# Gated three-branch token mixer layer followed by a squared-ReLU MLP

A Trainium2 kernel in Tile, and a series of changes to it. Each change is traced through the code, then its result is given.

The layer normalises its input, runs three mixing branches, gates and projects them, and ends with `mlp`, which the changes concern. `mlp` walks a list of up runs and down passes; each step multiplies one set of seven weight combinations by seven input combinations on TensorE, into seven PSUM tiles whose banks rotate by `(7 * r + j + 4) % 8`, with the eighth bank spare for the `rstd` generator. Weights pass through `raw`, `wsum` and `wsp`, which load, combine and split them, while ScalarE and VectorE evacuate the products and square the hidden units, which DMAs store to `self.rd`. Work keyed by step number sits in `todo`, and the deferred accumulator sums sit in `ends`, drained by `fold`. Most pools have one slot per tag, so a tile waits until every access to the previous holder is finished, and the `InOrder` wrappers keep each instruction issued through them behind the one traced just before it on its engine.

## The inputs

The reference program's inputs, by name, type and shape:

~~~text
x: float32 [1, 1024, 1024]
mem: float32 [1, 256, 1024]
norm_mix_g: float32 [1, 1024]
w_in: float32 [1, 1024, 6664]
b_igate: float32 [1, 4]
b_fgate: float32 [1, 4]
conv_w: float32 [1, 4, 1024]
conv_b: float32 [1, 1024]
m_norm_g: float32 [1, 1024]
dq_norm_g: float32 [1, 64]
dk_norm_g: float32 [1, 64]
lam_q1: float32 [1, 64]
lam_k1: float32 [1, 64]
lam_q2: float32 [1, 64]
lam_k2: float32 [1, 64]
subln_g: float32 [1, 128]
cq_norm_g: float32 [1, 128]
ck_norm_g: float32 [1, 128]
mem_norm_g: float32 [1, 1024]
w_mem_kv: float32 [1, 1024, 1536]
w_gate: float32 [1, 1024, 3072]
b_gate: float32 [1, 3072]
w_proj_m: float32 [1, 1024, 1024]
w_proj_d: float32 [1, 1024, 1024]
w_proj_c: float32 [1, 1024, 1024]
w_out: float32 [1, 1024, 1024]
norm_mlp_g: float32 [1, 1024]
w_up: float32 [1, 1024, 4096]
w_down: float32 [1, 4096, 1024]
~~~

## The kernel

This version passes the check below. Parts that the changes do not touch are left out, as marked.

~~~python
import math
from contextlib import ExitStack, contextmanager
import numpy as np
import concourse.bass as bass
import concourse.tile as tile
from concourse import mybir
from concourse.masks import make_identity
F32 = mybir.dt.float32
F32R = mybir.dt.float32r
AF = mybir.ActivationFunctionType
ALU = mybir.AluOpType
AX = mybir.AxisListType
PSUM = bass.MemoryType.PSUM
P = 128
D = 1024
S = 1024
NT = 8
NK = 8
EPS = 1e-6
NEG = -1.0e30
LAM_INIT = 0.8 - 0.6 * math.exp(-0.3 * 0)
R_MIX, R_MEM, R_MLP, R_MN, R_CB, R_CW, R_BG = 0, 8, 16, 24, 32, 40, 72
R_SUB, R_CQ, R_CK, R_DQ, R_DK, R_END = 96, 97, 98, 99, 100, 101
def f32(ap):
    return ap.bitcast(F32)
class Banks:
    def __init__(self, enter, name):
        self.pools = [enter(name=f"{name}{i}", bufs=1, space=PSUM) for i in range(8)]
    def tile(self, shape, dt, tag, name):
        return self.pools[int(tag[-1])].tile(shape, dt, tag=tag, name=name)
class Ring:
    def __init__(self, pools):
        self.pools, self.i = pools, -1
    def tile(self, *a, **k):
        self.i += 1
        return self.pools[self.i % len(self.pools)].tile(*a, **k)
class InOrder:
    def __init__(self, tc, eng):
        self.tc, self.eng = tc, eng
    def __getattr__(self, n):
        f = getattr(self.eng, n)
        def g(*a, **k):
            return self.tc.keep_in_program_order(f(*a, **k))
        return g
class Layer:
    def __init__(self, tc, a, out):
        self.tc, self.nc, self.a, self.out = tc, tc.nc, a, out
        self.V, self.A = tc.nc.vector, tc.nc.scalar
        self.n = 0
    def name(self, s):
        self.n += 1
        return f"{s}_{self.n}"
    pinned, defer = False, None
    nmm, kmm = 0, 2
    def pin(self, ins):
        if self.pinned:
            self.tc.keep_in_program_order(ins)
    def mm(self, out, l, r, start, stop):
        self.pin(self.nc.tensor.matmul(out, l, r, start=start, stop=stop))
    def transpose(self, out, x):
        self.pin(self.nc.tensor.transpose(out, x, self.ident))
    def other_tile(self):
        return self.pmm.tile([P, 512], F32, tag=f"mm{1 - self.nmm}", name=self.name("pr"))
    def po_tile(self):
        return self.ptp.tile([P, 512], F32, tag="tp", name=self.name("po"))
    def split2(self, hi, lo, src):
        self.A.copy(hi, src)
        low = lambda: self.V.tensor_sub(lo, src, f32(hi))
        if self.defer is None:
            low()
        else:
            self.defer.append(low)
# ... lines 73 to 80 left out
    def mm3(self, out, l, r, first, last):
        mm = self.mm
        mm(out, l[0], r[0], start=first, stop=False)
        mm(out, l[0], r[1], start=False, stop=False)
        mm(out, l[1], r[0], start=False, stop=last)
    @contextmanager
    def rings(self, *spec):
        with ExitStack() as c:
            yield [
                Ring([c.enter_context(self.tc.tile_pool(name=f"{n}{i}", bufs=1)) for i in range(k)]) for n, k in spec
            ]
    def rsqrt_mean(self, r, ss, width, n):
        g = self.nc.gpsimd
        g.tensor_scalar(r, ss, 1.0 / width, EPS, op0=ALU.mult, op1=ALU.add)
        g.tensor_tensor(out=r, in0=r, in1=self.mhalf[:, 0:n], op=ALU.pow)
    def load_w(self, src, n, kper):
# ... lines 97 to 99 left out
        for k0 in range(0, nk, kper):
            raw = self.rp.tile([P, kper * n], F32, tag="raw", name=self.name("raw"))
            nc.sync.dma_start(raw.rearrange("p (k n) -> p k n", k=kper), src[:, k0 : k0 + kper, :])
            t = self.wp.tile([P, 2, kper * n], F32R, tag="w", name=self.name("w"))
# ... lines 104 to 107 left out
    def mm_tile(self, n=512):
        self.nmm = (self.nmm + 1) % self.kmm
        return self.pmm.tile([P, 512], F32, tag=f"mm{self.nmm}", name=self.name("mm"))[:, 0:n]
    def tp_tile(self):
        return self.ptp.tile([P, 512], F32, tag="tp", name=self.name("tp"))
    def sc_tile(self):
        return self.psc.tile([P, 1024], F32, tag="sc", name=self.name("sc"))
# ... lines 115 to 137 left out
    def consts(self, tmp):
        nc, cp, a = self.nc, self.cp, self.a
        self.ident = cp.tile([P, P], F32, name="ident")
        make_identity(nc, self.ident)
        self.mhalf = cp.tile([P, 32], F32, name="mhalf")
        nc.gpsimd.memset(self.mhalf, -0.5)
        raw = tmp.tile([P, P], F32, name="vraw")
# ... lines 145 to 148 left out
        self.vec = cp.tile([P, P], F32, name="vec")
        nc.vector.tensor_copy(self.vec, ps[:, 0:P])
        v = self.vec
        self.dv = cp.tile([P, 40], F32, name="dv")
# ... lines 153 to 169 left out
        lv = tmp.tile([P, 256], F32, name="lamv")
        nc.sync.dma_start(lv, a["lamv"].partition_broadcast(P))
        pr = tmp.tile([P, 128], F32, name="lamp")
# ... lines 173 to 180 left out
    def norm_rows(self, src, r1, scr):
        nc = self.nc
        nc.scalar.activation(scr, src, AF.Square, accum_out=r1)
        self.rsqrt_mean(r1, r1, D, 1)
        nc.vector.tensor_scalar_mul(src, src, r1)
    def mem_kv(self, pool, tmp, xs):
        nc, a = self.nc, self.a
        memT = tmp.tile([P, NK, 2, 256], F32R, tag="memT", name="memT")
# ... lines 189 to 200 left out
        self.mkT = pool.tile([P, 4, 2, 256], F32R, name="mkT")
        self.mv = pool.tile([P, 2, 2, D], F32R, name="mv")
# ... lines 203 to 210 left out
        for t in range(2):
            ps = proj(w, t)
            kr = tmp.tile([P, 512], F32, tag="kr", name=self.name("kr"))
            nc.scalar.copy(kr, ps)
            scr = tmp.tile([P, D], F32, tag="sq", name=self.name("scr"))
            nc.scalar.activation(scr[:, 0:512], ps, AF.Square)
            r4 = tmp.tile([P, 4], F32, tag="r4", name=self.name("r4"))
# ... lines 218 to 233 left out
    def phase_x(self, kv, tmp):
        nc, a = self.nc, self.a
        def load(src, tag):
            x = tmp.tile([P, D], F32, tag=tag, name=self.name(tag))
            nc.sync.dma_start(x, src)
            return x
        def norm(x):
            r = tmp.tile([P, 1], F32, tag="r1", name=self.name("r1"))
            scr = tmp.tile([P, D], F32, tag="sq", name=self.name("scr"))
            self.norm_rows(x, r, scr)
# ... lines 244 to 249 left out
        def half(hf):
            for x in xs[4 * hf : 4 * hf + 4]:
                norm(x)
            for k in range(NK):
                if k % 2 == 0:
                    sc = self.sc_tile()
                ps = sc[:, k % 2 * 512 : k % 2 * 512 + 512]
                for i in range(4):
                    self.transpose(ps[:, i * P : (i + 1) * P], xs[4 * hf + i][:, k * P : (k + 1) * P])
                s = slice(hf * 512, (hf + 1) * 512)
                self.split(self.hT[:, k, 0, s], self.hT[:, k, 1, s], ps, self.vec[:, R_MIX + k : R_MIX + k + 1])
# ... lines 261 to 265 left out
    def store_y(self, b, kt, hf, y):
        self.nc.sync.dma_start(self.yd[b][kt, :, hf * 512 : (hf + 1) * 512], y)
    def branch_c(self, pool):
        nc, a = self.nc, self.a
        V = nc.vector
# ... lines 271 to 273 left out
        def stream():
            for t in range(NT):
# ... lines 276 to 281 left out
                qr = pool.tile([P, 512], F32, tag="qr", name=self.name("cqr"))
                nc.scalar.copy(qr, ps)
                scr = pool.tile([P, 512], F32, tag="cscr", name=self.name("cscr"))
                nc.scalar.activation(scr, ps, AF.Square)
                r4 = pool.tile([P, 4], F32, tag="cr4", name=self.name("cr4"))
# ... lines 287 to 293 left out
        def turn(t):
# ... lines 295 to 297 left out
            qT = pool.tile([P, 2, 512], F32R, tag="cqT", name=self.name("cqT"))
            self.split(qT[:, 0], qT[:, 1], pt, self.gc)
            Q[t].append(qT)
        def scores(t):
# ... lines 302 to 308 left out
            mx = pool.tile([P, 12], F32, tag="cmx", name=self.name("cmx"))
            V.tensor_reduce(mx[:, 0:4], sc.rearrange("p (h m) -> p h m", h=4), axis=AX.X, op=ALU.max)
            V.scalar_tensor_tensor(out=mx[:, 4:8], in0=mx[:, 0:4], scalar=-1.0, in1=r4, op0=ALU.mult, op1=ALU.mult)
            pe = pool.tile([P, D], F32, tag="cpe", name=self.name("cpe"))
# ... lines 313 to 323 left out
        def ptr(hf, h, j):
# ... lines 325 to 328 left out
            t = pool.tile([P, 2, 512], F32R, tag="cpT", name=self.name("cpT"))
            self.split(t[:, 0], t[:, 1], pt)
            pT[hf, h, j] = t
        def values(hf, h, v):
# ... lines 333 to 339 left out
            y = pool.tile([P, 512], F32, tag="y", name=self.name("yc"))
# ... lines 341 to 359 left out
    def gate_fetch(self, n):
        if n < 12 * NK and n not in self.graw:
            g, k = divmod(n, NK)
            r = self.grp.tile([P, 512], F32, tag="raw", name=self.name("raw"))
            self.nc.sync.dma_start(r.rearrange("p (k n) -> p k n", k=2), self.a["wgate"][g][:, k : k + 2, :])
            self.graw[n], self.graw[n + 1] = r[:, 0:256], r[:, 256:512]
    def gate_load(self):
# ... lines 367 to 373 left out
        t = self.gwp.tile([P, 2, 256], F32R, tag="w", name=self.name("w"))
# ... lines 375 to 377 left out
    def gate_steps(self, runs):
# ... lines 379 to 381 left out
        for run in runs:
            for r in range(run):
# ... lines 384 to 386 left out
                for q in range(4):
# ... lines 388 to 399 left out
                    t = self.gpool.tile([P, 512], F32, tag="gt", name=self.name("gt"))
# ... lines 401 to 413 left out
    def m_gates(self, pool, gi, gf):
        nc = self.nc
        V = nc.vector
        W = 32
        def tl(n):
            return pool.tile([W, P], F32, name=n)
# ... lines 420 to 441 left out
        two = pool.tile([W, 2], F32, name="g_two")
        V.tensor_copy(two[:, 0:1], ca[:, P - 1 : P])
        V.tensor_copy(two[:, 1:2], b[:, P - 1 : P])
        dr = nc.dram_tensor("g_dr", (W, 2), F32).ap()
        nc.sync.dma_start(dr, two)
        am = pool.tile([4, 8, 2], F32, name="g_am")
        nc.sync.dma_start(am, dr.rearrange("(t h) c -> h t c", h=4))
        am2 = pool.tile([4, 2, 8], F32, name="g_am2")
        V.tensor_copy(am2[:, 0], am[:, :, 0])
        V.tensor_copy(am2[:, 1], am[:, :, 1])
        m = pool.tile([4, 9], F32, name="g_m")
        V.memset(m, 0.0)
        V.tensor_tensor_scan(m[:, 1:9], am2[:, 0], am2[:, 1], 0.0, op0=ALU.max, op1=ALU.add)
        dm = nc.dram_tensor("g_dm", (8, 4), F32).ap()
        nc.sync.dma_start(dm.rearrange("t h -> h t"), m[:, 0:8])
        mp = pool.tile([W, 4], F32, name="g_mp")
# ... lines 458 to 468 left out
        self.dng = nc.dram_tensor("g_dng", (W, P), F32).ap()
        self.dwi = nc.dram_tensor("g_dwi", (W, P), F32).ap()
        dd = nc.dram_tensor("g_dd", (1, W), F32).ap()
# ... lines 472 to 474 left out
        self.decay = pool.tile([P, W], F32, name="g_dec")
        nc.sync.dma_start(self.decay, dd[0].partition_broadcast(P))
        self.bwa = (b, ws, aa)
    def m_gates2(self, pool):
        W = 32
        ps2 = self.tp_tile()
        for j, t in enumerate(self.bwa):
            self.pin(self.nc.tensor.transpose(ps2[:, j * W : (j + 1) * W], t, self.ident[0:W, 0:W]))
        self.gcol = pool.tile([P, 3 * W], F32, name="g_col")
        self.nc.vector.tensor_copy(self.gcol, ps2[:, 0 : 3 * W])
    def branch_m(self, pool, gp, tail):
        nc, a = self.nc, self.a
        V, G = nc.vector, nc.gpsimd
        W = 32
        self.pinned = True
        gi = gp.tile([P, W], F32, name="gi")
        gf = gp.tile([P, W], F32, name="gf")
        gb = gp.tile([P, 8], F32, name="gbias")
        nc.sync.dma_start(gb, a["gbias"].partition_broadcast(P))
        va = [gp.tile([P, 2, 258], F32R, name=f"va{t}") for t in range(8)]
# ... lines 495 to 500 left out
        def pieces():
            while src:
                d, hd, s, n = src.pop(0)
                d[hd] = []
                for k in range(0, NK, 2):
                    raw = self.rp.tile([P, 528], F32, tag="raw", name=self.name("raw"))
                    nc.sync.dma_start(raw[:, 0 : 2 * n].rearrange("p (k n) -> p k n", k=2), s[:, k : k + 2, :])
                    for i in range(2):
                        t = self.wp.tile([P, 2, 264], F32R, tag="w", name=self.name("w"))
# ... lines 510 to 515 left out
        H = {}
# ... lines 517 to 539 left out
        def conv(hd, hf, j, ps):
            h = H[hd, hf]
            x = pool.tile([P, 515], F32, tag="pre", name=self.name("pre"))
# ... lines 543 to 549 left out
            c = pool.tile([P, 512], F32, tag="cv", name=self.name("cv"))
# ... lines 551 to 556 left out
            th = pool.tile([P, 512], F32, tag="cth", name=self.name("cth"))
# ... lines 558 to 561 left out
            t = pool.tile([P, 2, 512], F32R, tag=("qh", "kh")[j], name=self.name(("qh", "kh")[j]))
# ... lines 563 to 567 left out
        def inter(hd, hf):
            h = H[hd, hf]
            wib = pool.tile([P, 512], F32, tag="wib", name=self.name("wib"))
# ... lines 571 to 575 left out
            qp = pool.tile([P, 2, 512], F32R, tag="qp", name=self.name("qp"))
            self.split(qp[:, 0], qp[:, 1], wib, 0.25 * 128.0**-0.5)
            h["qp"] = qp
        def krows(hd, hf):
# ... lines 580 to 584 left out
            ks = pool.tile([P, 2, 512], F32R, tag="ks", name=self.name("ks"))
# ... lines 586 to 590 left out
        def decays(hd, hf):
            h = H[hd, hf]
            ngb = pool.tile([P, 512], F32, tag="ngb", name=self.name("ngb"))
# ... lines 594 to 606 left out
        def scores(hd, hf):
# ... lines 608 to 614 left out
            pT = pool.tile([P, 2, 512], F32R, tag="mpT", name=self.name("mpT"))
            self.split(pT[:, 0], pT[:, 1], ngb)
            h["pT"] = pT
        def chunk(hd, hf, i):
            h = H[hd, hf]
            t = hf * 4 + i
            if i == 0:
                h["hS"] = pool.tile([P, 4, 256], F32, tag="hS", name=self.name("hS"))
                h["ss"] = pool.tile([P, 8], F32, tag="hss", name=self.name("hss"))
# ... lines 624 to 635 left out
            if t < NT - 1:
                Cn = pool.tile([P, 258], F32, tag="C", name=self.name("C"))
# ... lines 638 to 643 left out
                Ch = pool.tile([P, 2, 258], F32R, tag="Ch", name=self.name("Ch"))
                self.split(Ch[:, 0], Ch[:, 1], Cn)
                H["C"], H["Ch"] = Cn, Ch
            den = pool.tile([P, 1], F32, tag="den", name=self.name("den"))
# ... lines 648 to 651 left out
            scr = pool.tile([P, 256], F32, tag="mscr", name=self.name("mscr"))
# ... lines 653 to 655 left out
        def final(hd, hf, m):
# ... lines 657 to 668 left out
            y = pool.tile([P, 512], F32, tag="y", name=self.name("ym"))
# ... lines 670 to 672 left out
        def ogate(hd, hf, ps):
            t_ = pool.tile([P, 512], F32, tag="tho", name=self.name("tho"))
            nc.scalar.activation(t_, ps, AF.Tanh, scale=0.5)
            H[hd, hf]["tho"].append(t_)
# ... lines 677 to 698 left out
        def more(hd):
            src.extend([(wqk, hd, a["wmqk"][hd], 256), (wv, hd, a["wmv"][hd], 256), (wo, hd, a["wmo"][hd], 256)])
# ... lines 701 to 706 left out
        B = [64, 128] + [160 + 64 * i for i in range(6)]
# ... lines 708 to 744 left out
    def d_weights(self):
        raw = {}
        def load(hd, k):
            r = self.rp.tile([P, 768], F32, tag="raw", name=self.name("raw"))
            self.nc.sync.dma_start(r.rearrange("p (k n) -> p k n", k=2), self.a["wd"][hd][:, k : k + 2, :])
            raw[hd, k], raw[hd, k + 1] = r[:, 0:384], r[:, 384:768]
        self.dw = {}
        for hd in range(8):
            self.dw[hd] = []
            for k in range(NK):
# ... lines 755 to 760 left out
                t = self.wp.tile([P, 2, 384], F32R, tag="w", name=self.name("w"))
# ... lines 762 to 764 left out
    def d_gemm(self, pool, kv):
        nc = self.nc
        V, A = self.V, self.A
        self.after, self.prep = [], []
        def turns(raws, rr, vh):
            qT = pool.tile([P, 2, 512], F32R, tag="dq", name=self.name("dq"))
            kd = pool.tile([P, 2, 512], F32R, tag="dk", name=self.name("dk"))
            kl = pool.tile([P, 2, 512], F32R, tag="dkl", name=self.name("dkl"))
            def turn(c):
                pt = self.other_tile()
                for i in range(4):
                    self.transpose(pt[:, i * P : (i + 1) * P], raws[i][:, c].rearrange("p a d -> p (a d)"))
                return pt
            def q_(c):
                lo = slice(64 - c * 64, 128 - c * 64)
                pt = turn(c)
# ... lines 781 to 784 left out
            def scale():
                for i in range(4):
                    k_ = raws[i][:, 2:4].rearrange("p c a d -> p c (a d)")
                    V.tensor_mul(k_, k_, rr[:, i, 2:4].unsqueeze(2).broadcast_to([P, 2, P]))
            def k_(c):
                pt = turn(2 + c)
                A.copy(kd[:, c], pt)
                V.tensor_sub(kl[:, c], pt, f32(kd[:, c]))
                if c == 1:
                    kv.append((qT, kd, kl, vh, rr))
            none = lambda: None
            return [(lambda: q_(0), none), (lambda: q_(1), scale), (lambda: k_(0), none), (lambda: k_(1), none)]
        def evict(ps, i, raws, vh, rr):
            v = pool.tile([P, 2, P], F32R, tag="dv", name=self.name("dv"))
            self.split2(v[:, 0], v[:, 1], ps[:, 256:384])
            rw = pool.tile([P, 4, 2, 64], F32, tag="draw", name=self.name("draw"))
            A.copy(rw, ps[:, 0:256].rearrange("p (a d) -> p a d", a=4).unsqueeze(2).broadcast_to([P, 4, 2, 64]))
            scr = pool.tile([P, 256], F32, tag="dscr", name=self.name("dscr"))
# ... lines 803 to 805 left out
            def rest():
                V.tensor_reduce(rr[:, i], scr.rearrange("p (a d) -> p a d", a=4), axis=AX.X, op=ALU.add)
                if i == 3:
                    rl = rr.rearrange("p a b -> p (a b)")
                    self.rsqrt_mean(rl, rl, 64, 16)
                    self.prep = turns(raws, rr, vh)
            self.after.append(rest)
        for j in range(16):
            hd, hf = divmod(j, 2)
            w = self.dw[hd]
            rr = pool.tile([P, 4, 4], F32, tag="drr", name=self.name("drr"))
# ... lines 817 to 826 left out
    def branch_d(self, pool, dw):
        nc = self.nc
        self.pinned = True
        V, A = self.V, self.A = InOrder(self.tc, nc.vector), InOrder(self.tc, nc.scalar)
# ... lines 831 to 833 left out
        NS = 64
        def fill(n):
            for _ in range(n):
                if next(gemm, None) is None and self.gdone < 288:
                    next(gates)
        def after():
            while self.after:
                self.after.pop(0)()
# ... lines 842 to 848 left out
        def lows():
            d, self.defer = self.defer, None
            for f in d:
                f()
        def scores(s, c):
# ... lines 854 to 857 left out
            if c == 0:
                info[s] = [
                    [pool.tile([P, D], F32, tag=f"dpe{q}", name=self.name("dpe")) for q in range(2)],
                    pool.tile([P, 8], F32, tag="dst", name=self.name("dst")),
# ... lines 862 to 865 left out
            for h2 in range(hf + 1):
                w_ = 512 if h2 < hf else (i + 1) * P
                o = sc[:, h2 * 512 : h2 * 512 + w_]
                self.mm(o, q_, kv[hd * 2 + h2][1][:, c, 0:w_], start=True, stop=False)
                self.mm(o, q_, kv[hd * 2 + h2][2][:, c, 0:w_], start=False, stop=True)
            V.tensor_tensor_reduce(
                out=sc[:, 0:n], in0=sc[:, 0:n], in1=self.tmask[:, D - n : D], scale=1.0, scalar=-3.0e38,
                op0=ALU.add, op1=ALU.max, accum_out=t8[:, c : c + 1],
            )
            V.scalar_tensor_tensor(
                out=t8[:, 2 + c : 3 + c], in0=t8[:, c : c + 1], scalar=-1.0, in1=rr[:, i, c : c + 1],
                op0=ALU.mult, op1=ALU.mult,
            )
            def exp():
                A.activation(
                    pe[c][:, 0:n], sc[:, 0:n], AF.Exp, bias=t8[:, 2 + c : 3 + c], scale=rr[:, i, c : c + 1],
                    accum_out=t8[:, 4 + c : 5 + c],
                )
            return exp
        def combine(s):
            n = (s % 8 + 1) * P
            pe, t8 = info[s]
            V.reciprocal(t8[:, 6:8], t8[:, 4:6])
            V.scalar_tensor_tensor(
                out=t8[:, 7:8], in0=t8[:, 7:8], scalar=t8[:, 4:5], in1=self.nlam, op0=ALU.mult, op1=ALU.mult
            )
            V.scalar_tensor_tensor(
                out=pe[0][:, 0:n], in0=pe[1][:, 0:n], scalar=t8[:, 7:8], in1=pe[0][:, 0:n], op0=ALU.mult, op1=ALU.add
            )
        def turn(s, h2):
# ... lines 896 to 901 left out
            aT = pool.tile([P, 2, 512], F32R, tag="daT", name=self.name("daT"))
# ... lines 903 to 908 left out
        def values(s):
# ... lines 910 to 914 left out
            for h2 in range(hf + 1):
# ... lines 916 to 918 left out
                for j in range(nb):
                    s_ = slice(j * P, (j + 1) * P)
                    last = h2 == hf and j == nb - 1
                    self.mm(po[:, 0:256], aT[:, 0, s_], v[j].rearrange("p a d -> p (a d)"), start=first, stop=False)
                    self.mm(po[:, 0:128], aT[:, 1, s_], v[j][:, 0], start=False, stop=last)
                    first = False
            if i == 0:
                oS[s // 4] = pool.tile([P, 4, P], F32, tag="doS", name=self.name("doS"))
            o = oS[s // 4]
            A.activation(o[:, i], po[:, 0:128], AF.Copy, scale=t8[:, 6:7])
            V.scalar_tensor_tensor(
                out=o[:, i], in0=po[:, 128:256], scalar=t8[:, 6:7], in1=o[:, i], op0=ALU.mult, op1=ALU.add
            )
        def norm(hh, part):
            o = oS[hh]
            if part == 0:
                scr = pool.tile([P, 512], F32, tag="dscr2", name=self.name("dscr2"))
                A.activation(scr, o.rearrange("p a d -> p (a d)"), AF.Square)
                sums[hh] = scr
            if part == 1:
                so = pool.tile([P, 4], F32, tag="dso", name=self.name("dso"))
                V.tensor_reduce(so, sums[hh].rearrange("p (a d) -> p a d", a=4), axis=AX.X, op=ALU.add)
                self.rsqrt_mean(so, so, 128, 4)
                sums[hh] = so
            if part == 2:
                V.tensor_mul(o, o, sums[hh].unsqueeze(2).broadcast_to([P, 4, P]))
            if part == 3:
# ... lines 946 to 948 left out
                y = pool.tile([P, 512], F32, tag="y", name=self.name("yd"))
# ... lines 950 to 963 left out
        for s in range(NS + 5):
# ... lines 965 to 969 left out
            if 1 <= s <= NS:
                combine(s - 1)
            if hh >= 1 and i == 0:
                norm(hh - 1, 1)
            fill(4)
            if 2 <= s < NS + 2:
                values(s - 2)
            if hh >= 1 and i == 1:
                norm(hh - 1, 2)
            p = self.prep.pop(0) if self.prep else None
            if p:
                p[0]()
            fill(1)
            if hh >= 1 and i == 2:
                norm(hh - 1, 3)
            if more:
# ... lines 986 to 1007 left out
            if p:
                p[1]()
            if 2 <= s < NS + 2 and i == 3:
                norm(hh, 0)
        assert self.gdone == 288 and len(kv) == 16
        self.pinned = False
        self.V, self.A = nc.vector, nc.scalar
    PROD = ((0, 0), (1, 2), (4, 4), (5, 5), (2, 6), (3, 3), (6, 1))
    PASSES = (
# ... lines 1017 to 1022 left out
    def mlp(self, one, gl, sp, rb, ssq, E):
        tc, nc, a = self.tc, self.nc, self.a
        V0, S0, A0, G0 = nc.vector, nc.sync, nc.scalar, nc.gpsimd
        V, S, A, G = (InOrder(tc, e) for e in (V0, S0, A0, G0))
        half = lambda d, f, hf: d[f, :, hf * 512 : (hf + 1) * 512]
        one_ = lambda n: E(name=n, bufs=1)
        xo2, xo3, acc0, wop1, xtp, xrp, xo0, xo1, wr0, wr1, wop2, top, wop3, ev, wr3, wr2 = (
            one_(n)
            for n in (
                "xo2", "xo3", "acc0", "wop1", "xtp", "xrp", "xo0", "xo1", "wr0", "wr1", "wop2", "top", "wop3", "ev",
                "wr3", "wr2",
            )
# ... lines 1035 to 1040 left out
        srcs = [a["wup"][u][:, kp] for u, kps in ups for kp in kps]
        nup = len(srcs)
        srcs += [a["wdown"][g][:, q] for g, qs in self.PASSES for q in qs]
        raws, W = [], []
        def raw(S=S):
            n = len(raws)
            if n < len(srcs):
                r = wrp.tile([P, 8, P], F32, tag="wraw", name=self.name("wraw"))
                S.dma_start(r[:, 0:4], srcs[n])
                raws.append(r)
        def wsum(n, G=G):
            if n < len(srcs):
                r = raws[n]
                G.tensor_add(r[:, 4], r[:, 0], r[:, 3])
                G.tensor_sub(r[:, 5], r[:, 4], r[:, 1])
                G.tensor_sub(r[:, 6], r[:, 1], r[:, 0])
                G.tensor_sub(r[:, 7], r[:, 2], r[:, 5])
        def wsp(A=A, V=V):
            m = len(W)
            if m < len(srcs):
                wo = wop.tile([P, 7, 2, P], F32R, tag="wo", name=self.name("wo"))
                split(wo[:, :, 0], wo[:, :, 1], raws[m][:, 1:8], A, V)
                W.append(wo)
        def split(hi, lo, src, A=A, V=V):
            A.copy(hi, src)
            V.tensor_sub(lo, src, f32(hi))
        def sums(b, V=V, G=G):
            t = xtp.tile([P, 4, 512], F32, tag="xt", name=self.name("xts"))
            G.tensor_sub(t[:, 2], b[:, 2], b[:, 0])
            V.tensor_sub(t[:, 0], b[:, 0], b[:, 1])
            V.tensor_sub(t[:, 1], b[:, 2], t[:, 0])
            V.tensor_sub(t[:, 3], b[:, 3], t[:, 1])
            return t
        X = {}
        def up_x(kp, A=A, V=V, G=G):
            b = xrp.tile([P, 4, 512], F32, tag="xr", name=self.name("xr"))
# ... lines 1077 to 1079 left out
            xo = slots[kp].tile([P, 7, 2, 512], F32R, tag="xo", name=self.name("xo"))
# ... lines 1081 to 1087 left out
        def down_load(q):
            if q == 0:
                pools = [(gl[0], "gl", 0, 1), (gl[1], "gl", 1, 1), (sp, "ssq", 2, 1), (top, "top", 3, 4)]
            else:
                pools = [(slots[(q - 1) % 4], "xo", 0, 7)]
            parts[q] = []
            for p_, tag, i, n in pools:
                t = p_.tile([P, n, 2, 512], F32R, tag=tag, name=self.name("xd"))
                for c0 in range(0, n, 4):
                    c1 = min(c0 + 4, n)
                    S.dma_start(f32(t[:, c0:c1, 1]), self.rd[q, :, i + c0 : i + c1])
                parts[q] += [t[:, c0 : min(c0 + 2, n)] for c0 in range(0, n, 2)]
            X[1, q] = [(t[:, j, 0], t[:, j, 1]) for t in parts[q] for j in range(t.shape[1])]
        def down_split(q):
            t = parts[q].pop(0)
            split(t[:, :, 0], t[:, :, 1], f32(t[:, :, 1]))
        todo = {}
        def at(n, f):
            todo.setdefault(n, []).append(f)
        n0 = {}
        m = nup
        for g, qs in self.PASSES:
            for q in qs:
                n0.setdefault(q, []).append(m)
                m += 1
        at(nup - 20, lambda: down_load(0))
        for i in (15, 15, 14, 11, 10):
            at(nup - i, lambda: down_split(0))
        for q in range(1, 16):
            at(nup - 5 + q if q < 5 else n0[q - 4][-1], lambda q=q: down_load(q))
            for i in (3, 2, 2, 2) if q == 1 else (4, 3, 2, 2):
                at(n0[q][0] - i, lambda q=q: down_split(q))
        for g, i in ((0, -8), (1, 1), (2, 4), (3, 8)):
            at(nup + i, lambda g=g: acc_tiles(g))
        def tl(n):
            return ev.tile([P, 512], F32, tag=n, name=self.name(n))
        def combine(ms, psum):
            m1, m2, m6, m7, m4, m5, m3 = ms
            u2, c11, u3, c21 = m1, m2, m7, m4
            if psum:
                u2, c11, u3, c21 = (tl(n) for n in ("u2", "c11", "u3", "c21"))
                A.copy(u2, m1)
            V.tensor_add(c11, u2, m2)
            V.tensor_add(u2, u2, m6)
            V.tensor_add(u3, u2, m7)
            V.tensor_add(c21, u3, m4)
            yield u2, c11, u3, c21
            V.tensor_add(u3, u3, m5)
            V.tensor_add(u2, u2, m5)
            V.tensor_add(u2, u2, m3)
            yield None
        hid = {}
        def squares(u, cs):
            b = hid[u] = xrp.tile([P, 4, 512], F32, tag="xr", name=self.name("rq"))
            for i in (1, 3, 2, 0):
                hf = i % 2
                V.scalar_tensor_tensor(
                    out=cs[i], in0=cs[i], scalar=0.0, in1=rb[:, hf * 512 : (hf + 1) * 512], op0=ALU.max, op1=ALU.mult
                )
                A.activation(b[:, i], cs[i], AF.Square)
            A.dma_start(self.rd[u, :, 0:3], b[:, 1:4])
        def sums_up(u, V=V):
            hid[u] = sums(hid[u], V)
        def store(u):
            S.dma_start(self.rd[u, :, 3:7], hid.pop(u))
        tt = top.tile([P, 2704], F32, tag="top", name="pt_dg")
        dg = tt[:, 1536:2560].rearrange("p (t n) -> p t n", t=NT)
        ones = tt[:, 2560:2688]
        G0.memset(ones, 1.0)
        st = tt[:, 2688 : 2688 + NT]
        def rstd():
            bank = yield
            ps = self.pw.tile([P, 512], F32, tag=bank, name=self.name("px"))
            for t in range(NT):
                self.mm(ps[:, t : t + 1], ssq[:, t * P : (t + 1) * P], ones[:, 0:1], start=True, stop=True)
            V.tensor_copy(st, ps[:, 0:NT])
            self.rsqrt_mean(st, st, D, NT)
            bank = yield
            for t in range(NT):
                V.tensor_scalar_mul(dg[:, t], self.ident, st[:, t : t + 1])
            for hf in range(2):
                bank = yield
                ps = self.pw.tile([P, 512], F32, tag=bank, name=self.name("px"))
# ... lines 1171 to 1177 left out
        for m in range(3):
            raw(S0)
            wsum(m, G0)
            if m < 2:
                wsp(A0, V0)
        for kp in range(2):
            for f in up_x(kp, *un):
# ... lines 1185 to 1189 left out
        for i in range(2):
            at(i, lambda: late.pop(0)())
        at(2, lambda: late.extend(up_x(3)))
        for i in range(2):
            at(2 + i, lambda: late.pop(0)())
        accs, ends = {}, []
        def fold(n):
            if n >= nup + 57:
                k = n - nup - 54 + (n >= nup + 60) - (n == nup + 58)
            else:
                k = 2
            for _ in range(min(k, len(ends))):
                f, x, y = ends.pop(0)
                V.tensor_add(x, x, y)
                if f:
                    S.dma_start(f, x)
        def acc_tiles(g):
            if g == 0:
                t = [acc0.tile([P, 512], F32, name=f"acc{i}") for i in range(8)]
                accs["x"] = t.pop()
            if g == 1:
                t = [tl(n) for n in ("u2", "c11", "u3", "c21")]
                r = one.tile([P, D], F32, tag="rb2", name="acc_rb")
                t += [r[:, 0:512], r[:, 512:], accs["x"]]
            if g == 2:
                x = xrp.tile([P, 4, 512], F32, tag="xr", name="acc_xr")
                y = xtp.tile([P, 4, 512], F32, tag="xt", name="acc_xt")
                t = [y[:, i] for i in range(4)] + [x[:, i] for i in range(3)]
            if g == 3:
                t = []
                for p_, tag in ((gl[0], "gl"), (gl[1], "gl"), (sp, "ssq")):
                    x = p_.tile([P, 2, 512], F32, tag=tag, name=self.name("acc_y"))
                    t += [x[:, 0], x[:, 1]]
                t.append(top.tile([P, 512], F32, tag="top", name="acc_t"))
            accs[g] = t
            for j, f, hf in ((1, 0, 1), (6, 0, 0), (4, 1, 1), (5, 1, 0)):
                S.dma_start(t[j], half(self.x1d, 2 * g + f, hf))
        runs = [(u, kps, -1) for u, kps in ups] + [(g, qs, 1) for g, qs in self.PASSES]
        last = len(runs) - 1
        n = -1
        seen = {}
        for r, (u, kps, ph) in enumerate(runs):
            bank = lambda j: f"p{(7 * r + j + 4) % 8}"
            ps = [self.pw.tile([P, 512], F32, tag=bank(j), name=self.name(f"p{j}")) for j in range(7)]
            for run in (kps[0:1], kps[1:2], kps[2:4]) if r == last else [(q,) for q in kps]:
                n += len(run)
                for j, (l, x) in enumerate(self.PROD):
# ... lines 1237 to 1239 left out
                    if (r, q, j) in ((0, 1, 1), (1, 1, 6), (1, 2, 6), (1, 3, 3)):
                        rs.send(bank(7))
                for i in range(len(run)):
                    m = n - len(run) + 1 + i
                    wsp()
                    raw()
                    wsum(m + 4)
                if run[-1] != kps[-1]:
                    for f in todo.pop(n, []):
                        f()
                    if n > nup:
                        fold(n)
            if ph < 0:
                if r == 0:
                    part = [tt[:, i * 512 : (i + 1) * 512] for i in range(3)] + [
                        g_.tile([P, 512], F32, tag="gl", name=self.name("pt")) for g_ in gl
                    ]
                    q_ = sp.tile([P, D], F32, tag="ssq", name="pt5")
                    part += [q_[:, 0:512], q_[:, 512:]]
                    for t, m in zip(part, ps):
                        A.copy(t, m)
                elif r == 2:
                    for t, m in zip(part, ps):
                        V.tensor_add(t, t, m)
                    h = combine(part, False)
                    c0 = []
                    at(n + 1, lambda h=h: c0.extend(next(h)))
                    at(n + 2, lambda h=h: next(h))
                    at(n + 3, lambda: squares(0, c0))
                    at(n + 4, lambda: sums_up(0))
                    at(n + 5, lambda: store(0))
                else:
                    h = combine(ps, True)
                    cs = next(h)
                    next(h)
                    k = 1 if r in (1, 3) or u == 15 else 0
                    if k:
                        at(n + 1, lambda u=u, cs=cs: squares(u, cs))
                    else:
                        squares(u, cs)
                    at(n + 1 + k, lambda u=u: sums_up(u, G if u == 15 else V))
                    at(n + 2 + k, lambda u=u: store(u))
# ... lines 1282 to 1284 left out
            g = u
            seen[g] = seen.get(g, 0) + 1
            a1, a2, a6, a7, a4, a5, a3 = A_ = accs[g]
            add = V.tensor_add
            o = lambda f, hf, t: S.dma_start(half(self.out, 2 * g + f, hf), t)
            fin = seen[g] == (5, 5, 5, 4)[g]
            if r < last:
                if seen[g] == 1:
                    V.tensor_sub(a3, a3, a5)
                for j in range(7):
                    if seen[g] == 1 and j in (0, 2, 3):
# ... lines 1296 to 1298 left out
            for f in todo.pop(n, []):
                f()
            fold(n)
            if r == last:
                m1, m2, m6, m7, m4, m5, m3 = ps
# ... lines 1304 to 1318 left out
                o(0, 0, a6)
            elif fin or (g == 3 and seen[g] == 3):
                o = lambda f, hf: half(self.out, 2 * g + f, hf) if fin else None
                ends += [
                    (o(0, 1), a2, a1), (None, a6, a1), (None, a7, a6), (o(1, 1), a4, a7), (o(1, 0), a7, a5),
                    (None, a6, a5), (o(0, 0), a6, a3),
                ]
        assert not todo and not ends, todo
        self.pinned = False
    def k_tiles(self, pool, rawp, src):
        out = []
        for k in range(NK):
            raw = rawp.tile([P, D], F32, tag="kraw", name=self.name("kraw"))
            self.nc.sync.dma_start(raw, src[k])
            t = pool.tile([P, 2, D], F32R, tag="kt", name=self.name("kt"))
# ... lines 1334 to 1338 left out
        def step(ps, m, hf, k):
            c = slice(m * P, (m + 1) * P)
            self.mm3(ps, (w[k][0][:, c], w[k][1][:, c]), (x(k, 0, hf), x(k, 1, hf)), k == 0, k == NK - 1)
# ... lines 1342 to 1354 left out
    def tail(self):
        tc, nc, a = self.tc, self.nc, self.a
        V, G = nc.vector, nc.gpsimd
        half = lambda d, f, hf: d[f, :, hf * 512 : (hf + 1) * 512]
        cut = lambda t, i, hf: t[:, i, hf * 512 : (hf + 1) * 512]
        def fetch(d, f, hf):
            t = self.gl.tile([P, 512], F32, tag="gl", name=self.name("gl"))
            nc.sync.dma_start(t, half(d, f, hf))
            return t
        c9 = ExitStack()
        with ExitStack() as c0:
            E = lambda *x, **k: c0.enter_context(tc.tile_pool(*x, **k))
            one = E(name="tone", bufs=1)
            rb = one.tile([P, D], F32, tag="rb2", name="rb2")
            sp = E(name="ssq", bufs=1)
            ssq = sp.tile([P, D], F32, tag="ssq", name="ssq")
            gl = [E(name=f"gl{i}", bufs=1) for i in range(2)]
            self.gl = Ring(gl)
            with ExitStack() as c1:
                E = lambda *x, **k: c1.enter_context(tc.tile_pool(*x, **k))
                self.pmm, self.kmm, self.nmm = Banks(E, "pmm2"), 8, 3
                if True:
# ... lines 1377 to 1379 left out
                    hole = E(name="hole", bufs=1).tile([P, 7 * 256], F32, name="hole")
# ... lines 1381 to 1385 left out
                    hi = [[mtp.tile([P, 512], F32R, name=f"mh{k}_{hf}") for hf in range(2)] for k in range(NK)]
                    mg, lo = {}, {}
                    for bi, b in enumerate((2, 0, 1)):
                        ys = self.k_tiles(ysp, rawp, self.yd[b])
                        for g in range(4):
                            def merge(m, hf, ps):
                                ft = g * 2 + m
                                t = fetch(self.gdr, b * 8 + ft, hf)
                                if bi == 0:
                                    mg[ft, hf] = mlp.tile([P, 512], F32, tag="ml", name=self.name("mg"))
                                o = mg[ft, hf] if bi == 0 else t
                                V.scalar_tensor_tensor(out=o, in0=t, scalar=1.0, in1=ps, op0=ALU.add, op1=ALU.mult)
                                if bi == 1:
                                    G.tensor_add(mg[ft, hf], mg[ft, hf], t)
                                if bi == 2:
                                    V.tensor_add(t, mg[ft, hf], t)
                                    lo[ft, hf] = mlp.tile([P, 512], F32R, tag="ml", name=self.name("ml"))
# ... lines 1403 to 1405 left out
                    for g in range(4):
                        def res(m, hf, ps):
                            f = g * 2 + m
                            s = slice(hf * 512, (hf + 1) * 512)
                            x = fetch(a["xT"], f, hf)
                            V.scalar_tensor_tensor(out=x, in0=ps, scalar=0.5, in1=x, op0=ALU.mult, op1=ALU.add)
                            nc.sync.dma_start(half(self.x1d, f, hf), x)
                            if f == 0:
                                nc.scalar.activation(ssq[:, s], x, AF.Square)
                            else:
                                q = op.tile([P, 512], F32, tag="sq", name=self.name("sq"))
                                nc.scalar.activation(q, x, AF.Square)
                                G.tensor_add(ssq[:, s], ssq[:, s], q)
                            h = op.tile([P, 512], F32, tag="h2", name=self.name("h2"))
                            nc.scalar.activation(h, x, AF.Copy, scale=self.vec[:, R_MLP + f : R_MLP + f + 1])
# ... lines 1421 to 1423 left out
            self.pw = Banks(lambda *x, **k: c9.enter_context(tc.tile_pool(*x, **k)), "pw")
            self.mlp(one, gl, sp, rb, ssq, lambda *x, **k: c9.enter_context(tc.tile_pool(*x, **k)))
            c9.close()
    def run(self):
        tc, nc = self.tc, self.nc
        with ExitStack() as ctx:
            E = lambda *x, **k: ctx.enter_context(tc.tile_pool(*x, **k))
            self.cp = E(name="consts", bufs=1)
            with tc.tile_pool(name="ctmp", bufs=1) as ctmp, tc.tile_pool(name="ptc", bufs=1, space=PSUM) as self.ptp:
                self.consts(ctmp)
            c = self.cp
            self.one0 = c.tile([P, 2], F32, name="one0")
            self.zero2 = c.tile([P, 2], F32, name="zero2")
# ... lines 1437 to 1439 left out
            self.tmaskT = c.tile([P, P], F32, name="tmaskT")
# ... lines 1441 to 1445 left out
            dt = lambda n, s: nc.dram_tensor(n, s, F32).ap()
# ... lines 1447 to 1451 left out
            with ExitStack() as c1:
                E1 = lambda *x, **k: c1.enter_context(tc.tile_pool(*x, **k))
# ... lines 1454 to 1457 left out
                self.hT = hp.tile([P, NK, 2, S], F32R, name="hT")
                with ExitStack() as c2:
                    E2 = lambda *x, **k: c2.enter_context(tc.tile_pool(*x, **k))
# ... lines 1461 to 1463 left out
                    with tc.tile_pool(name="ptmp", bufs=1) as tmp0, tc.tile_pool(name="ptmp2", bufs=2) as tmp, tc.tile_pool(name="ptmp8", bufs=8) as tmp8:
                        class T:
                            def tile(_, shape, dt, tag, name):
                                p = tmp8 if tag == "xk" else tmp if tag in ("mx", "sq", "r1", "r4") else tmp0
                                return p.tile(shape, dt, tag=tag, name=name)
                        self.phase_x(kv, T())
                    self.gates = self.gate_steps((1, 1, 1, 3, 6))
                    with tc.tile_pool(name="pc", bufs=2) as pc, tc.tile_pool(name="pc1", bufs=1) as pc1, tc.tile_pool(name="pc3", bufs=3) as pc3, tc.tile_pool(name="pc4", bufs=6) as pc4, tc.tile_pool(name="wpc", bufs=8) as self.gwp, tc.tile_pool(name="rpc", bufs=2) as self.grp:
                        class T2:
                            def tile(_, shape, dt, tag, name):
                                p = {"cpe": pc4, "cpT": pc3, "cscr": pc1, "gt": pc1, "cqT": pc1}.get(tag, pc)
                                return p.tile(shape, dt, tag=tag, name=name)
                        self.gpool = T2()
                        self.branch_c(T2())
                with self.rings(("wpm", 25), ("rpm", 3)) as (self.wp, self.rp), tc.tile_pool(name="gm", bufs=1) as gm, tc.tile_pool(name="pm1", bufs=1) as pm1, tc.tile_pool(name="pm", bufs=2) as pm, tc.tile_pool(name="pm3", bufs=3) as pm3:
                    class T3:
                        def tile(_, shape, dt, tag, name):
                            p = pm3 if tag == "pre" else pm if tag in ("tho", "cv", "Ch", "C", "hss", "den") else pm1
                            return p.tile(shape, dt, tag=tag, name=name)
                    self.gpool, self.gwp, self.grp = T3(), self.wp, self.rp
                    self.branch_m(T3(), gm, 1)
                with self.rings(("rpg", 2), ("ptm", 1), ("wpg", 14)) as (self.rp, ptm, self.wp):
# ... lines 1486 to 1488 left out
                    with tc.tile_pool(name="pg", bufs=2) as self.gpool:
# ... lines 1490 to 1493 left out
                    with tc.tile_pool(name="pd", bufs=2) as pd, tc.tile_pool(name="pd3", bufs=3) as pd3, tc.tile_pool(name="pdm", bufs=1) as pdm, tc.tile_pool(name="pd5", bufs=7) as pd5, tc.tile_pool(name="pdv", bufs=5) as pdv, tc.tile_pool(name="pdv2", bufs=17) as pdv2, tc.tile_pool(name="pd4", bufs=4) as pd4:
                        self.tmask = ptm.tile([P, D], F32, name="tmask")
# ... lines 1496 to 1500 left out
                        class T4:
                            def tile(_, shape, dt, tag, name):
                                tag = "dscr2" if tag == "gt" else tag
                                p = pd5 if tag == "draw" else pdv if tag == "drr" else pdv2 if tag == "dv" else pd4 if tag in ("dk", "dkl") else pdm if tag == "dpe1" else pd3 if tag in ("daT", "dst") else pdm if tag in ("dscr", "dscr2", "y") else pd
                                return p.tile(shape, dt, tag=tag, name=name)
                        self.gpool = T4()
                        self.branch_d(T4(), dw)
                    with tc.tile_pool(name="pgh", bufs=2) as self.gpool:
# ... lines 1509 to 1511 left out
_IN_SHAPES = {}
def pack(i):
    w_in = i["w_in"][0]
    def grp(w, cols):
        return np.ascontiguousarray(w[:, cols].reshape(-1, P, len(cols)).transpose(1, 0, 2))
# ... lines 1517 to 1529 left out
    def quads(m):
        k, n = m.shape
        q = m.reshape(k // 256, 2, P, n // 256, 2, P)
        q = np.stack([q[:, 0, :, :, 1], q[:, 0, :, :, 0], q[:, 1, :, :, 0], q[:, 1, :, :, 1]], 0)
        return q.transpose(3, 2, 1, 0, 4)
# ... lines 1535 to 1551 left out
def kernel(**inputs):
# ... lines 1553 to 1557 left out
    for k, v in w.items():
        v = np.ascontiguousarray(v)
        arrays[f"in_{k}"] = v
        args[k] = nc.dram_tensor(f"in_{k}", v.shape, mybir.dt.from_np(v.dtype), kind="ExternalInput").ap()
    out = nc.dram_tensor("out_0", (NK, P, S), F32, kind="ExternalOutput").ap()
# ... lines 1563 to 1567 left out
~~~

## The check

Each version is built for the chip and then run in the instruction-level simulator with its race detector on. The run must end, and the outputs must be finite and agree with the reference within bounds. A version can fail by a data race (a PSUM bank conflict among them), a semaphore race, a deadlock, NaN or inf, wrong values, a read of memory that it has not written, or a refusal by the build. The simulator fills memory that was never written with NaN and refuses most reads of bytes that still belong to an earlier tile. Tile gives a tile its slot at its first write; tiles of one tag take their slots in the order in which the code first writes them, while other ready work may be reordered; a deadlock over slots is found when the kernel is built.

## Change 1, to the kernel above

This one passes the check and is taken as given; a later change starts from it.

~~~diff
--- before.py
+++ after.py
@@ -1251,11 +1251,10 @@
                         fold(n)
             if ph < 0:
                 if r == 0:
-                    part = [tt[:, i * 512 : (i + 1) * 512] for i in range(3)] + [
-                        g_.tile([P, 512], F32, tag="gl", name=self.name("pt")) for g_ in gl
-                    ]
-                    q_ = sp.tile([P, D], F32, tag="ssq", name="pt5")
-                    part += [q_[:, 0:512], q_[:, 512:]]
+                    part = [tt[:, i * 512 : (i + 1) * 512] for i in range(3)]
+                    for g_ in gl:
+                        q_ = g_.tile([P, D], F32, tag="gl", name=self.name("pt"))
+                        part += [q_[:, 0:512], q_[:, 512:]]
                     for t, m in zip(part, ps):
                         A.copy(t, m)
                 elif r == 2:
~~~

## Change 2, on top of change 1

This one passes the check and is taken as given; some later changes start from it.

~~~diff
--- before.py
+++ after.py
@@ -1114,10 +1114,10 @@
         for i in (15, 15, 14, 11, 10):
             at(nup - i, lambda: down_split(0))
         for q in range(1, 16):
-            at(nup - 5 + q if q < 5 else n0[q - 4][-1], lambda q=q: down_load(q))
+            at(nup + (-4, -3, 2, 5)[q - 1] if q < 5 else n0[q - 4][-1], lambda q=q: down_load(q))
             for i in (3, 2, 2, 2) if q == 1 else (4, 3, 2, 2):
                 at(n0[q][0] - i, lambda q=q: down_split(q))
-        for g, i in ((0, -8), (1, 1), (2, 4), (3, 8)):
+        for g, i in ((0, -24), (1, 1), (2, 4), (3, 7)):
             at(nup + i, lambda g=g: acc_tiles(g))
         def tl(n):
             return ev.tile([P, 512], F32, tag=n, name=self.name(n))
@@ -1137,15 +1137,20 @@
             V.tensor_add(u2, u2, m3)
             yield None
         hid = {}
-        def squares(u, cs):
-            b = hid[u] = xrp.tile([P, 4, 512], F32, tag="xr", name=self.name("rq"))
-            for i in (1, 3, 2, 0):
+        def relu(cs, ii):
+            for i in ii:
                 hf = i % 2
                 V.scalar_tensor_tensor(
                     out=cs[i], in0=cs[i], scalar=0.0, in1=rb[:, hf * 512 : (hf + 1) * 512], op0=ALU.max, op1=ALU.mult
                 )
+        def sq(u, cs):
+            b = hid[u] = xrp.tile([P, 4, 512], F32, tag="xr", name=self.name("rq"))
+            for i in (1, 3, 2, 0):
                 A.activation(b[:, i], cs[i], AF.Square)
             A.dma_start(self.rd[u, :, 0:3], b[:, 1:4])
+        def squares(u, cs):
+            relu(cs, (1, 3, 2, 0))
+            sq(u, cs)
         def sums_up(u, V=V):
             hid[u] = sums(hid[u], V)
         def store(u):
@@ -1161,7 +1166,8 @@
             for t in range(NT):
                 self.mm(ps[:, t : t + 1], ssq[:, t * P : (t + 1) * P], ones[:, 0:1], start=True, stop=True)
             V.tensor_copy(st, ps[:, 0:NT])
-            self.rsqrt_mean(st, st, D, NT)
+            G.tensor_scalar(st, st, 1.0 / D, EPS, op0=ALU.mult, op1=ALU.add)
+            G.tensor_tensor(out=st, in0=st, in1=self.mhalf[:, 0:NT], op=ALU.pow)
             bank = yield
             for t in range(NT):
                 V.tensor_scalar_mul(dg[:, t], self.ident, st[:, t : t + 1])
@@ -1244,10 +1250,13 @@
                     wsp()
                     raw()
                     wsum(m + 4)
+                if n == nup + 60:
+                    fold(n)
+                    wsp()
                 if run[-1] != kps[-1]:
                     for f in todo.pop(n, []):
                         f()
-                    if n > nup:
+                    if n > nup and n != nup + 60:
                         fold(n)
             if ph < 0:
                 if r == 0:
@@ -1271,13 +1280,18 @@
                     h = combine(ps, True)
                     cs = next(h)
                     next(h)
-                    k = 1 if r in (1, 3) or u == 15 else 0
-                    if k:
+                    k = 1 if r in (1, 3) else 0
+                    if r == 1:
+                        at(n + 1, lambda cs=cs: relu(cs, (1, 3, 2, 0)))
+                        at(n + 2, lambda u=u, cs=cs: sq(u, cs))
+                    elif k:
                         at(n + 1, lambda u=u, cs=cs: squares(u, cs))
+                    elif u < 15:
+                        squares(u, cs)
                     else:
-                        squares(u, cs)
-                    at(n + 1 + k, lambda u=u: sums_up(u, G if u == 15 else V))
-                    at(n + 2 + k, lambda u=u: store(u))
+                        k = 2
+                    at(n + 1 + k, lambda u=u: sums_up(u))
+                    at(n + (2 if u == 15 else 1) + 1 + (k if u < 15 else 0), lambda u=u: store(u))
                 for f in todo.pop(n, []):
                     f()
                 continue
@@ -1288,13 +1302,17 @@
             o = lambda f, hf, t: S.dma_start(half(self.out, 2 * g + f, hf), t)
             fin = seen[g] == (5, 5, 5, 4)[g]
             if r < last:
-                if seen[g] == 1:
-                    V.tensor_sub(a3, a3, a5)
                 for j in range(7):
+                    if seen[g] == 1 and j == 4:
+                        V.tensor_sub(a3, a3, a5)
                     if seen[g] == 1 and j in (0, 2, 3):
                         A.copy(A_[j], ps[j])
                     else:
                         add(A_[j], A_[j], ps[j])
+                    if n == nup + 1 and j in (1, 5):
+                        relu(cs, (1, 3) if j == 1 else (2, 0))
+                if n == nup + 1:
+                    sq(15, cs)
             for f in todo.pop(n, []):
                 f()
             fold(n)
~~~

## Change 3, to the kernel above

~~~diff
--- before.py
+++ after.py
@@ -1237,7 +1237,7 @@
                     for i, q in enumerate(run):
                         w = W[n - len(run) + 1 + i]
                         self.mm3(ps[j], (w[:, l, 0], w[:, l, 1]), X[ph, q][x], q == kps[0], q == kps[-1])
-                    if (r, q, j) in ((0, 1, 1), (1, 1, 6), (1, 2, 6), (1, 3, 3)):
+                    if (r, q, j) in ((1, 1, 0), (1, 2, 0), (1, 2, 5), (1, 3, 1)):
                         rs.send(bank(7))
                 for i in range(len(run)):
                     m = n - len(run) + 1 + i
~~~

The change moves the four `rs.send(bank(7))` calls that drive `rstd`, so that the first falls in the second up run instead of the first. Two things are to be checked: whether the `rstd` matmuls read `ssq` before tile `pt5` takes its slot at the end of run 0, and whether the spare bank is free at each send and `rb` complete before the first `squares`.

`sp` is opened with `bufs=1`, and its tag `ssq` has one slot, held by the tile `ssq`. The first send now falls at `(1, 1, 0)`, so the `rstd` matmuls that read `ssq` belong to run 1. At the end of run 0, `part[5]` and `part[6]` are the halves of `pt5`, tagged `ssq`. The copy of `ps[5]` is the first write of `pt5`, so it waits for `ssq` to be released, which needs those later matmuls.

In run 1 `bank(7)` is (7 + 7 + 4) % 8 = 2. Run 0's `ps[6]` sits in (6 + 4) % 8 = 2, and its reader is the copy into the second half of `pt5`. The circle closes: `pt5` waits for the `rstd` matmuls, their tile `px` waits for bank 2, and bank 2 waits for the copy into `pt5`.

Bank 1 is caught too: run 1's `ps[6]` needs (7 + 6 + 4) % 8 = 1, held by run 0's `ps[5]`, whose copy is the blocked first write. The `wo` slots stay held by tiles that run 1's blocked matmuls have still to read, so a later weight copy of `wsp` finds no slot and the `wraw` slot it reads stays taken. The build deadlocks.

Verdict: it deadlocks.

Result: the version deadlocked.

~~~text
DeadlockException: Deadlock detected!
Tile pt5_15676 (needed by I-15682, InstTensorCopy from kernel.py::43) is waiting for a slot of tag 'ssq' of pool 'ssq' (bufs=1); all of that tag's slots are held by ssq_13054.
Tile wo_2492_15766 (needed by I-15767, InstTensorCopy from kernel.py::43) is waiting for a slot of tag 'wo' of pool 'wop3' (bufs=1); all of that tag's slots are held by wo_2473_15633.
Tile wraw_2496_15815 (needed by I-15816, InstDMACopy from kernel.py::43) is waiting for a slot of tag 'wraw' of pool 'wr1' (bufs=1); all of that tag's slots are held by wraw_2474_15636.
Tile p6_2485_15692 (needed by I-15711, InstMatmult from kernel.py::59) is waiting for a slot of tag 'p1' of pool 'pw1' (bufs=1); all of that tag's slots are held by p5_2471_15610.
[cut]
~~~

## Change 4, on top of change 2

~~~diff
--- before.py
+++ after.py
@@ -1200,10 +1200,7 @@
             at(2 + i, lambda: late.pop(0)())
         accs, ends = {}, []
         def fold(n):
-            if n >= nup + 57:
-                k = n - nup - 54 + (n >= nup + 60) - (n == nup + 58)
-            else:
-                k = 2
+            k = {57: 3, 58: 3, 59: 3, 60: 1, 61: 20}.get(n - nup, 2)
             for _ in range(min(k, len(ends))):
                 f, x, y = ends.pop(0)
                 V.tensor_add(x, x, y)
@@ -1243,7 +1240,7 @@
                     for i, q in enumerate(run):
                         w = W[n - len(run) + 1 + i]
                         self.mm3(ps[j], (w[:, l, 0], w[:, l, 1]), X[ph, q][x], q == kps[0], q == kps[-1])
-                    if (r, q, j) in ((0, 1, 1), (1, 1, 6), (1, 2, 6), (1, 3, 3)):
+                    if (r, q, j) in ((1, 1, 0), (1, 2, 0), (1, 2, 5), (1, 3, 1)):
                         rs.send(bank(7))
                 for i in range(len(run)):
                     m = n - len(run) + 1 + i
~~~

The change replaces the formula for `k` in `fold` with a table and moves all four `rs.send(bank(7))` calls into the second up run. Two things are to be checked: whether `ssq` still holds the sums of squares when the later `rstd` matmuls read it, and whether the new counts empty `ends` in order before the last run's epilogue uses the accumulators.

In the version it starts from, `part` lies in `tt` and two `gl` tiles, so the `ssq` slot passes next to the `(sp, "ssq", 2, 1)` tile of `down_load(0)` at `nup - 20`, step 44 of 64. All four sends lie in run 1, within the first eight steps. There `bank(7)` is (7 + 7 + 4) % 8 = 2, which held run 0's `ps[6]`. That tile's copy goes into a `gl` half and waits for nothing of `rstd`. `ssq` is therefore intact when read, the bank comes free, and `rb` is issued before the `relu` that run 1 schedules at `n + 1`.

`ends` receives seven entries at a time, at ends of passes before the last run: three final passes and the third of `g` = 3, 28 entries. Sixteen units for each of four groups make 64 down steps, and the slices `kps[0:1], kps[1:2], kps[2:4]` give the last run four of them, `nup + 60` to `nup + 63`. Even with arrivals at 56, 57, 58 and 59, the counts 3, 3, 3 leave 19. The single call at 60 leaves 18, and 20 at 61 takes them all. `pop(0)` keeps the order, and the epilogue follows step `nup + 63`.

Verdict: it passes the check.

Result: the version passed the check.

## Change 5, on top of change 2

~~~diff
--- before.py
+++ after.py
@@ -1200,10 +1200,7 @@
             at(2 + i, lambda: late.pop(0)())
         accs, ends = {}, []
         def fold(n):
-            if n >= nup + 57:
-                k = n - nup - 54 + (n >= nup + 60) - (n == nup + 58)
-            else:
-                k = 2
+            k = {57: 3, 58: 3, 59: 3, 60: 1, 61: 20}.get(n - nup, 2)
             for _ in range(min(k, len(ends))):
                 f, x, y = ends.pop(0)
                 V.tensor_add(x, x, y)
@@ -1243,7 +1240,7 @@
                     for i, q in enumerate(run):
                         w = W[n - len(run) + 1 + i]
                         self.mm3(ps[j], (w[:, l, 0], w[:, l, 1]), X[ph, q][x], q == kps[0], q == kps[-1])
-                    if (r, q, j) in ((0, 1, 1), (1, 1, 6), (1, 2, 6), (1, 3, 3)):
+                    if (r, q, j) in ((1, 1, 0), (1, 2, 0), (1, 2, 5), (1, 3, 1)):
                         rs.send(bank(7))
                 for i in range(len(run)):
                     m = n - len(run) + 1 + i
@@ -1280,18 +1277,13 @@
                     h = combine(ps, True)
                     cs = next(h)
                     next(h)
-                    k = 1 if r in (1, 3) else 0
-                    if r == 1:
-                        at(n + 1, lambda cs=cs: relu(cs, (1, 3, 2, 0)))
-                        at(n + 2, lambda u=u, cs=cs: sq(u, cs))
-                    elif k:
+                    k = 1 if r in (1, 3) or u == 15 else 0
+                    if k:
                         at(n + 1, lambda u=u, cs=cs: squares(u, cs))
-                    elif u < 15:
+                    else:
                         squares(u, cs)
-                    else:
-                        k = 2
-                    at(n + 1 + k, lambda u=u: sums_up(u))
-                    at(n + (2 if u == 15 else 1) + 1 + (k if u < 15 else 0), lambda u=u: store(u))
+                    at(n + 1 + k, lambda u=u: sums_up(u, G if u == 15 else V))
+                    at(n + 2 + k, lambda u=u: store(u))
                 for f in todo.pop(n, []):
                     f()
                 continue
~~~

The change gives `fold` a table of counts, moves the `rs.send` calls into the second up run, and again schedules unit 15's `squares`, `sums_up` and `store` through `at`. Two things are to be checked: whether `ends` is empty before the last run's epilogue, and whether unit 15's `cs` is multiplied by `rb` exactly once, given the `relu` and `sq` calls at `n == nup + 1`.

`ends` gets seven entries at a time from three final passes and the third pass of `g` = 3, 28 in all, by `nup + 59`. With arrivals as late as 56 to 59, the counts 3, 3, 3 leave 19, one goes at 60, and 20 at 61 removes the rest before the epilogue. The accumulators are complete there.

Unit 15's run ends at `nup - 1`. With `k` = 1, `squares(15, cs)` runs at `nup`, and its `relu` overwrites `cs[i]` in place with max(c, 0) · `rb`. The block under `if n == nup + 1` is still present. In the version it starts from, only that block sets `hid[15]`, which `sums_up` needs, so a pass does end at `nup + 1`.

There `relu` multiplies the same `cs` by `rb` again, and `sq(15, cs)` replaces `hid[15]` and rewrites `self.rd[15, :, 0:3]`. `sums_up`, popped from `todo` after that block, and `store` at `nup + 2` take the replaced tile. All of unit 15's stored operands carry `rb` to the fourth power instead of the second. `down_load(15)` feeds them to the down products, so one of sixteen terms of the output is wrongly scaled.

Verdict: it gives wrong values.

Result: the version gave wrong values.

~~~text
output 0 (1, 1024, 1024): relative error 2.413e-01 (under 2e-2 is asked for); farthest at (0, 340, 114): -30.029876708984375 for -181.609130859375
~~~
